# A change to a kernel

A Trainium2 kernel in raw Bass. Each change is traced through the code before it is run; then its result is given, and at the end why.

## The inputs

From the reference program:

~~~python
D_MODEL = 1024
BATCH = 1
SEQ = 512
DEPTH = 1
DEC_BATCH = 8
DEC_SEQ = 1
PAST_LEN = 2048
PAGE_SIZE = 128
HEAD_DIM = 64
MIX_WIDTH = D_MODEL
SGU_GROUPS = (MIX_WIDTH // 2) // HEAD_DIM
ATT_HEADS = (MIX_WIDTH // 2) // HEAD_DIM
SGU_WIDTH = SGU_GROUPS * HEAD_DIM
ATT_WIDTH = ATT_HEADS * HEAD_DIM
PROJ_COLS = 2 * SGU_WIDTH + 3 * ATT_WIDTH
CHUNK = 128
BLOCK = 128
DILATED_PATTERNS = ((128, 1), (512, 4), (2048, 16))
MAX_WINDOW = 2048
ROPE_THETA = 10000.0
N_EXPERT_GROUPS = 4
EXPERTS_PER_GROUP = 8
N_EXPERTS = N_EXPERT_GROUPS * EXPERTS_PER_GROUP
EXPERT_TOP_K = 2
D_EXPERT = 128
EPS = 1e-6
kernel_name = "hybrid_sgu_dilated_attn_hmoe_step"
_drawn_inputs = setup_inputs
def setup_inputs(seed: int = 0) -> dict:
    key = jax.random.key(seed)
    ks = jax.random.split(key, 20)
    f32 = jnp.float32
    nrm = lambda k, shape, scale: jax.random.normal(k, shape, f32) * scale
    buf = min(MAX_WINDOW, PAST_LEN)
    return {
        "x_prompt": nrm(ks[0], (BATCH, SEQ, D_MODEL), 1.0),
        "x_sample": nrm(ks[1], (DEC_BATCH, DEC_SEQ, D_MODEL), 1.0),
        "cache_win_k": nrm(ks[2], (DEPTH, DEC_BATCH, buf, ATT_HEADS, HEAD_DIM), 1.0),
        "cache_win_v": nrm(ks[3], (DEPTH, DEC_BATCH, buf, ATT_HEADS, HEAD_DIM), 1.0),
        "ln1_g": 1.0 + nrm(ks[4], (DEPTH, D_MODEL), 0.02),
        "w_in": nrm(ks[5], (DEPTH, D_MODEL, PROJ_COLS), D_MODEL ** -0.5),
        "sgu_norm_g": 1.0 + nrm(ks[6], (DEPTH, SGU_GROUPS, HEAD_DIM), 0.02),
        "sgu_w": nrm(ks[7], (DEPTH, SGU_GROUPS, CHUNK, CHUNK), CHUNK ** -0.5),
        "sgu_b": 1.0 + nrm(ks[8], (DEPTH, SGU_GROUPS, CHUNK), 0.02),
        "w_out": nrm(ks[9], (DEPTH, MIX_WIDTH, D_MODEL), MIX_WIDTH ** -0.5),
        "ln2_g": 1.0 + nrm(ks[10], (DEPTH, D_MODEL), 0.02),
        "w_router_group": nrm(ks[11], (DEPTH, D_MODEL, N_EXPERT_GROUPS), D_MODEL ** -0.5),
        "b_router_group": nrm(ks[12], (DEPTH, N_EXPERT_GROUPS), 0.01),
        "w_router_expert": nrm(ks[13], (DEPTH, D_MODEL, N_EXPERTS), D_MODEL ** -0.5),
        "b_router_expert": nrm(ks[14], (DEPTH, N_EXPERTS), 0.01),
        "w_gate": nrm(ks[15], (DEPTH, N_EXPERTS, D_MODEL, D_EXPERT), D_MODEL ** -0.5),
        "w_up": nrm(ks[16], (DEPTH, N_EXPERTS, D_MODEL, D_EXPERT), D_MODEL ** -0.5),
        "w_down": nrm(ks[17], (DEPTH, N_EXPERTS, D_EXPERT, D_MODEL), D_EXPERT ** -0.5),
        "lnf_g": 1.0 + nrm(ks[18], (D_MODEL,), 0.02),
    }
def setup_inputs(seed=0):
    import zlib
    import numpy as np
    out = dict(_drawn_inputs(seed))
    spreads = {}
    factors = {'sgu_norm_g': 2.786, 'ln2_g': 2.704, 'b_router_expert': 5.683, 'lnf_g': 2.908}
    for name, (base, spread) in spreads.items():
        noise = np.random.default_rng([zlib.crc32(name.encode()), seed]).standard_normal(out[name].shape)
        drawn = base * np.exp(spread * noise) if base else spread * noise
        out[name] = __import__('jax').numpy.asarray(drawn.astype(out[name].dtype))
    for name, factor in factors.items():
        out[name] = (out[name] * factor).astype(out[name].dtype)
    return out
~~~

## The kernel

This version passes the check below. Parts that the changes do not touch are left out, as marked.

~~~python
from contextlib import ExitStack
import numpy as np
import concourse.bass as bass
# ... lines 4 to 9 stand in the diff
P = 128
D = 1024
KD = D // P
SEQ = 512
NS = 8
NT = SEQ // P + 1
HEADS, HD = 8, 64
W = HEADS * HD
PAST = 2048
DILATIONS = (1, 4, 16)
NPAT = len(DILATIONS)
NG, EPG = 4, 8
NE = NG * EPG
FE = 128
CAP = 64
PAIRS = NE // 2
ROUNDS = -(-(SEQ + NS) // CAP)
TOTAL = ROUNDS * PAIRS
# ... lines 28 to 31 left out
FAR = 1.0e6
# ... lines 33 to 36 left out
C_IOTA = C_LTRI + P
C_M100 = C_IOTA + TOTAL
C_ECODE = C_M100 + EPG
C_VAL = C_ECODE + NE
# ... lines 41 to 47 stand in the diff
def constants():
    c = np.zeros((P, C_END), np.float32)
    r = np.arange(P)
    c[:, C_IDENT:C_IDENT + P] = np.eye(P)
# ... lines 52 to 67 left out
    c[:, C_IOTA:C_IOTA + TOTAL] = np.arange(TOTAL)
    c[:, C_M100:C_M100 + EPG] = np.arange(EPG) - 100
    c[:, C_ECODE:C_ECODE + NE] = 1024 * np.arange(NE)
    for k in range(2):
        for t in range(NT):
            at = C_VAL + 2 * (k * NT + t)
            c[:, at] = t * P + r + 1
            c[:, at + 1] = k * ROWS + t * P + r + 1
    bh = np.arange(NS * HEADS)
# ... lines 77 to 82 stand in the diff
TILES = range(NT)
UNITS = [("q", t) for t in TILES] + [("k", 0)]
for _t in range(1, NT):
    UNITS += [("k", _t), ("bq", _t - 1)]
# ... lines 87 to 91 left out
UNIT = {u: n for n, u in enumerate(UNITS)}
# ... lines 93 to 97 left out
    return scalar, sum((u[0] in BY_SCALAR) == scalar for u in UNITS[:n + 1])
TURNS = [("h", 2 * t + c) for t in range(NT) for c in range(2)]
TURNS += [("q", t) for t in range(NT - 1)] + [("k", t) for t in range(NT - 1)]
# ... lines 101 to 106 stand in the diff
                  ("u", 1), ("pv", 4), ("pv", 5), ("u", 2), ("pv", 6), ("u", 3), ("pv", 7), ("u", 4)]:
    FILL += [(_kind, _t, part) for part in range(NPAT if _kind == "pv" else KD)]
def fill_of(n):
    return FILL[len(FILL) * n // len(TASKS):len(FILL) * (n + 1) // len(TASKS)]
def finished_in(n):
    return [(kind, t) for kind, t, part in fill_of(n) if kind != "pv" and part == KD - 1]
def build(nc, x_prompt, x_sample, cache_k, cache_v, ln1_g, w_in, sgu_g, sgu_wt, sgu_w, sgu_bt, sgu_b,
# ... lines 114 to 117 left out
    with ExitStack() as ctx:
        def sb(name, shape, dt=F32):
            return ctx.enter_context(nc.sbuf_tensor(name, shape, dt))
        def sem(name):
            return ctx.enter_context(nc.semaphore(name))
        x = sb("x", [P, NT, D])
        hT = sb("hT", [P, KD, SEQ + NS])
        wring = sb("wring", [P, 2, KD * W])
        att = sb("att", [P, 4096])
        vring = sb("vring", [P, 3072])
        h2T = sb("h2T", [P, KD, P])
        gain = sb("gain", [P, D])
        gv = sb("gv", [P, 512])
        big = sb("big", [P, 4 * 6144])
        ident = sb("ident", [P, P])
# ... lines 133 to 139 stand in the diff
        negm = sb("negm", [P, 32])
        den = sb("den", [P, 32])
        stat = sb("stat", [P, 72])
        epsc = sb("epsc", [P, 1])
        flag = sb("flag", [P, 1], I32)
        def cut(base, at, *shape):
            n = int(np.prod(shape))
            v = base[:, at:at + n]
            if len(shape) == 2:
                return v.rearrange("p (a b) -> p a b", a=shape[0])
            if len(shape) == 3:
                return v.rearrange("p (a b c) -> p a b c", a=shape[0], b=shape[1])
            return v
        m100 = small[:, 0:EPG]
        ecode = small[:, EPG:EPG + NE]
        o = EPG + NE
        val = small[:, o:o + 4 * NT].rearrange("p (a v) -> p a v", v=2)
# ... lines 157 to 162 stand in the diff
        qn = cut(big, 4608, 2, W)
        qs = cut(big, 5632, W)
        kn = cut(big, 6144, NT, W)
        vn = cut(big, 8704, NT, W)
        kring = cut(big, 11264, 2, NPAT, W)
        prod = cut(big, 14336, NPAT, W)
        ptm = cut(big, 11264, NPAT, NS, NS * HEADS)
        masked = cut(big, 12800, W)[0:NS * HEADS]
        diag = cut(big, 13312, NS * HEADS)[0:NS * HEADS]
        own = cut(big, 13376, NS * HEADS)[0:NS]
        attn = cut(big, 15872, 4, W)
        sqt = cut(big, 17920, W)
        hbuf = cut(big, 15872, 2, D)
        vv = cut(big, 18432, NT, W)
        uu = cut(big, 20992, NT, W)
        cos = cut(big, 23552, NT, HD)
        sin = cut(big, 23552 + NT * HD, NT, HD)
        bcol = cut(big, 24192, HEADS)
        w00 = cut(big, 24200, HEADS)[0:NS]
        b0 = cut(big, 24208, HEADS)[0:NS]
        ew = big[:, :].rearrange("p (s m e n) -> p s m e n", s=4, m=3, e=2)
# ... lines 184 to 186 left out
        yrow = cut(wring[:, 1, :], 0, 2, D)
        sg = cut(wring[:, 1, :], 2048, 2, 2 * CAP)
        hid = cut(wring[:, 1, :], 2048 + 256, 2, 2 * CAP)
        idxg = wring[:, 1, 2560:2562].bitcast(I32)
        idxs = wring[:, 1, 2562:2564].bitcast(I32)
        s_sb = cut(att, 0, 2, 512)
        p_sb = cut(att, 1024, 2, 512)
        pt_sb = cut(att, 2048, 2, 512)
        qb = cut(att, 3072, 2, 512)
        rtmp = cut(att, 0, W)
        vr = cut(vring, 0, 2, NPAT, W)
        selb = cut(vring, 0, NS, P)
        h2n = cut(vring, 0, 2, D)
        wt = h2T
        gvb = gv[:, 0:W]
        sall = gv[0:NS * HEADS, 0:NPAT * P + 1]
        at = [0]
        def route(*shape):
            n = int(np.prod(shape))
# ... lines 206 to 212 stand in the diff
        gpick = route(NT, NG)
        gidx = route(NT)
        lmul = route(NT, NE)
        sel = route(NT, EPG)
        sel2 = route(NT, EPG)
        pickt = route(NT, EPG)
        m12 = route(2, NT)
        i12 = route(2, NT)
        o12 = route(2 * NT, EPG)
        ex = route(NT)
        gates = route(2, NT)
        O = route(2, NT, NE)
        M = route(NT, NE)
# ... lines 226 to 237 stand in the diff
        gain_in = sem("gain_in")
        ident_in, rope_in, mask_in, consts_in, selb_in, gv_in, wt_in, wt_mask = [
            sem(n) for n in ("ident_in", "rope_in", "mask_in", "consts_in", "selb_in", "gv_in", "wt_in", "wt_masked")]
        w_loaded = [sem(f"w_loaded{i}") for i in range(7)]
        k_in = [sem(f"k_in{i}") for i in range(2)]
        v_in = [sem(f"v_in{i}") for i in range(2)]
        squares, h_ready = sem("squares"), sem("h_ready")
        tp_ready, tp_free = sem("tp_ready"), sem("tp_free")
        acc_ready, free_d, free_a = sem("acc_ready"), sem("acc_free_vector"), sem("acc_free_scalar")
        q_ready, k_ready = sem("q_ready"), sem("k_ready")
        s_ready, masked_s, exp_done, p_turned, pt_copied, pv_done, o_done = [
            sem(n) for n in ("s_ready", "masked_s", "exp_done", "p_turned", "pt_copied", "pv_done", "o_done")]
        ones_set, eps_set, rooted = sem("ones_set"), sem("eps_set"), sem("rooted")
        prods, sums = sem("prods"), sem("sums")
        self_s, st_ready, sall_ready, sexp, sp_ready, stb_ready, ptm_zeroed, ptm_ready, sample_pv, heads_masked, fin_ready, fin_copied = [
            sem(n) for n in ("self_s", "st_ready", "sall_ready", "sexp", "sp_ready", "stb_ready", "ptm_zeroed", "ptm_ready",
                             "sample_pv", "heads_masked", "fin_ready", "fin_copied")]
        va_ready, sgu_s_ready = sem("va_ready"), sem("sgu_s_ready")
        sq2, h2_ready, r_done = sem("sq2"), sem("h2_ready"), sem("router_done")
        h2w = [sem(f"h2_written{t}") for t in range(NT)]
        dv = sem("vector_step")
        gexp_in, gexp, eexp_in, eexp = sem("gexp_in"), sem("gexp"), sem("eexp_in"), sem("eexp")
# ... lines 260 to 266 stand in the diff
        turned, xt_copied, gu_done, silu_done, hid_done, down_done, y_half_d, y_half_a = [
            sem(n) for n in ("turned", "xt_copied", "gate_up_done", "silu_done", "hid_done", "down_done", "y_half_d", "y_half_a")]
        rows_ready, out_k, out_v, out_s, y_out = sem("rows_ready"), sem("out_k"), sem("out_v"), sem("out_s"), sem("y_out")
        rows_in = [sem(f"rows_in{t}") for t in range(NT)]
        mixed, sq3, y_ready = sem("mixed"), sem("sq3"), sem("y_ready")
# ... lines 272 to 275 left out
        gate_v = [w[0].rearrange("e (p k) f -> p e (k f)", k=KD) for w in (w_gate, w_up)]
        down_v = w_down[0].rearrange("e p n -> p e n")
# ... lines 278 to 282 left out
                eng.wait_ge(free_a if scalar else free_d, count)
        def left(eng, unit):
            scalar, count = evacuated(UNIT[unit])
# ... lines 286 to 295 stand in the diff
            sp.dma_start(x[:, 0, :], xp[0]).then_inc(x_in[0], 16)
            for t in range(1, NT - 1):
                sp.dma_start(x[:, t, :], xp[t]).then_inc(x_in[t], 16)
            sp.dma_start(x[0:NS, NT - 1, :], xs).then_inc(x_in[NT - 1], 16)
            def load_w(n):
# ... lines 301 to 303 left out
                if n < 5:
                    at = GROUP_AT[W_ORDER[n]]
                    src = w_in_v[:, :, at:at + W]
                else:
                    src = w_out_v[:, :, (n - 5) * W:(n - 4) * W]
                sp.dma_start(dst, src).then_inc(w_loaded[n], 16)
            def load_k(b):
                if b >= 2:
                    sp.wait_ge(prods, b - 1)
                for p_, dil in enumerate(DILATIONS):
                    src = cache_k[0, b, PAST - P * dil:PAST:dil].rearrange("j h d -> j (h d)")
                    sp.dma_start(kring[:, b % 2, p_, :], src).then_inc(k_in[b % 2], 16)
            def load_v(b):
# ... lines 317 to 320 left out
                for p_, dil in enumerate(DILATIONS):
                    src = cache_v[0, b, PAST - P * dil:PAST:dil].rearrange("j h d -> j (h d)")
                    sp.dma_start(vr[:, b % 2, p_, :], src).then_inc(v_in[b % 2], 16)
# ... lines 324 to 338 left out
                load_v(b)
            load_w(6)
            sp.wait_ge(masked_s, len(TASKS))
# ... lines 342 to 348 stand in the diff
            sp.wait_ge(tp_ready, TURN[("sgu", NT - 1)] + 1)
# ... lines 350 to 380 stand in the diff
        def _(pool):
            nc.gpsimd.memset(epsc[:], EPS).then_inc(eps_set, 1)
            nc.gpsimd.memset(ones[:], 1.0).then_inc(ones_set, 1)
            pool.wait_ge(wt_in, 16)
            nc.gpsimd.affine_select(out=wt[:, :, :], in_=wt[:, :, :], compare_op=ALU.is_ge, fill=0.0, base=0,
                                    pattern=[[0, HEADS], [1, P]], channel_multiplier=-1).then_inc(wt_mask, 1)
            kp = k_prompt.rearrange("a b (t p) h d -> (a b p) t (h d)", p=P)
            vp = v_prompt.rearrange("a b (t p) h d -> (a b p) t (h d)", p=P)
            for b in range(NS):
# ... lines 390 to 397 left out
                nc.gpsimd.tensor_tensor(
                    prod[:, :, :], kring[:, b % 2],
                    qb[:, b % 2, :].unsqueeze(1).to_broadcast([P, NPAT, W]), ALU.mult).then_inc(prods, 1)
# ... lines 401 to 407 left out
            for t in range(NT):
                pool.wait_ge(h2_ready, t + 1)
                pool.dma_start(h2_dram[t * P:t * P + rows_of(t), :], h2n[0:rows_of(t), t % 2, :]).then_inc(h2w[t], 16)
# ... lines 411 to 415 left out
            pool.wait_ge(tab_ready, 1)
            def gather(n, b, first=False):
                if not first:
                    pool.wait_ge(turned, n - 1)
                nc.gpsimd.tensor_copy(idxg[:, b:b + 1], tab[:, bass.ds(n, 1)]).then_inc(gidx_copied, 1)
# ... lines 421 to 425 left out
            def scatter(n, b):
                pool.wait_ge(y_half_d, n + 1)
                pool.wait_ge(y_half_a, n + 1)
                nc.gpsimd.tensor_copy(idxs[:, b:b + 1], tab[:, bass.ds(n + TOTAL, 1)]).then_inc(sidx_copied, 1)
                pool.wait_ge(sidx_copied, n + 1)
                nc.gpsimd.indirect_dma_start(
                    out=y2_dram, out_offset=bass.IndirectOffsetOnAxis(ap=idxs[:, b:b + 1], axis=0),
# ... lines 433 to 445 left out
                for b in range(2):
                    pool.wait_ge(y_landed[b], 8 * last)
            work(0, PAIRS)
# ... lines 449 to 454 stand in the diff
                pool.wait_ge(s_, n_)
        @block.scalar
        def _(act):
# ... lines 458 to 461 left out
            act.dma_start(selb[0:NS], const[0:NS, C_SELB:C_END].rearrange("p (b n) -> p b n", b=NS)).then_inc(selb_in, 16)
# ... lines 463 to 465 left out
            act.dma_start(ltri[:, :], const[:, C_LTRI:C_LTRI + P]).then_inc(consts_in, 16)
            act.dma_start(iota[:, :], const[:, C_IOTA:C_IOTA + TOTAL]).then_inc(consts_in, 16)
            act.dma_start(small[:, :], const[:, C_M100:C_SELB]).then_inc(consts_in, 16)
# ... lines 469 to 473 left out
            def turn(unit, dst):
# ... lines 475 to 477 left out
                src = tp[n % 2][:, 0:4 * m].rearrange("p (c m) -> p c m", c=4)
                nc.scalar.activation(dst, src, ACT.Copy).then_inc(tp_free, 1)
            def cols(t):
                return slice(t * P, t * P + rows_of(t))
            def root(sem_, count, v):
                act.wait_ge(sem_, count)
                nc.scalar.activation(v, v, ACT.Sqrt, bias=epsc[0:v.shape[0], :]).then_inc(rooted, 1)
            act.wait_ge(eps_set, 1)
            def square(t):
# ... lines 487 to 490 left out
                nc.scalar.activation(hbuf[0:n, t % 2, :], x[0:n, t, :], ACT.Square, scale=D ** -0.5,
                                     accum_out=stat[0:n, t:t + 1]).then_inc(squares, 1)
# ... lines 493 to 502 left out
            def copy_unit(unit, dst):
                n = UNIT[unit]
                act.wait_ge(acc_ready, n + 1)
                nc.scalar.activation(dst, acc[n % 2][0:dst.shape[0], 0:W], ACT.Copy).then_inc(free_a, 1)
# ... lines 507 to 530 left out
            for n in range(len(TASKS)):
# ... lines 532 to 536 left out
                if n == 2:
                    act.wait_ge(sall_ready, 1)
                    nc.scalar.activation(sall, sall, ACT.Exp, bias=stat[0:64, 11:12],
                                         accum_out=stat[0:64, 12:13]).then_inc(sexp, 1)
# ... lines 541 to 549 left out
            def square2(t):
# ... lines 551 to 556 left out
                nc.scalar.activation(h2n[0:n, t % 2, :], x[0:n, t, :], ACT.Square, scale=D ** -0.5,
                                     accum_out=stat[0:n, 16 + t:17 + t]).then_inc(sq2, 1)
# ... lines 559 to 580 left out
            def silu(n, b):
                act.wait_ge(gu_done, n + 1)
                bank = (ptb, ovb)[b]
                src = bank[:, 0:4 * CAP].rearrange("p (e m c) -> p e m c", e=2, m=2)[:, :, 0, :]
                nc.scalar.activation(sg[:, b].rearrange("p (e c) -> p e c", e=2), src, ACT.Silu).then_inc(silu_done, 1)
            def copy_y(n, b, first=False):
# ... lines 587 to 589 left out
                bank = (acc, tp)[b]
                nc.scalar.activation(yrow[:, b, 512:1024], bank[1][:, :], ACT.Copy).then_inc(y_half_a, 1)
# ... lines 592 to 606 left out
                        copy_xt(n + 1, (n + 1) % 2)
                    copy_y(n, n % 2)
            work(0, PAIRS)
            act.wait_ge(flag_ready, 1)
# ... lines 611 to 622 stand in the diff
            def step(ins):
                steps[0] += 1
                ins.then_inc(dv, 1)
                dve.wait_ge(dv, steps[0])
            V = nc.vector
            def rsqrt(y, v, w):
                step(V.tensor_scalar(w.bitcast(I32), v.bitcast(I32), 1, None, ALU.logical_shift_right))
                step(V.tensor_scalar(y.bitcast(I32), w.bitcast(I32), -1.0, float(0x5F3759DF), ALU.mult, ALU.add))
                for _ in range(3):
                    step(V.tensor_tensor(w, y, y, ALU.mult))
                    step(V.scalar_tensor_tensor(out=w, in0=w, scalar=-0.5, in1=v, op0=ALU.mult, op1=ALU.mult))
                    step(V.scalar_tensor_tensor(out=y, in0=w, scalar=1.5, in1=y, op0=ALU.add, op1=ALU.mult))
            dve.wait_ge(gain_in, 16)
            for t in range(NT):
                n = rows_of(t)
                dve.wait_ge(rooted, t + 1)
                step(V.reciprocal(stat[0:n, 5 + t:6 + t], stat[0:n, t:t + 1]))
                V.scalar_tensor_tensor(out=hbuf[0:n, t % 2, :], in0=x[0:n, t, :], scalar=stat[0:n, 5 + t:6 + t],
                                       in1=gain[0:n, :], op0=ALU.mult, op1=ALU.mult).then_inc(h_ready, 1)
            def rope(kind, t):
                u = UNIT[(kind, t)]
                n = rows_of(t)
                dst = kn[0:n, t] if kind == "k" else (qn[0:n, t % 2] if t < NT - 1 else qs[0:n])
                z = acc[u % 2][0:n, 0:W].rearrange("p (h n) -> p h n", h=HEADS)
                d3 = dst.rearrange("p (h n) -> p h n", h=HEADS)
                t3 = rtmp[0:n].rearrange("p (h n) -> p h n", h=HEADS)
# ... lines 649 to 656 left out
                V.tensor_tensor(t3[:, :, half:HD], z[:, :, 0:half], tb(sin, half, HD), ALU.mult).then_inc(free_d, 1)
                dve.wait_ge(free_d, evacuated(u)[1])
                V.tensor_tensor(dst, dst, rtmp[0:n], ALU.add).then_inc(q_ready if kind == "q" else k_ready, 1)
                dve.wait_ge(q_ready if kind == "q" else k_ready, t + 1)
            def sum_prod(b):
                dve.wait_ge(prods, b + 1)
                V.tensor_reduce(sT[:, :, b * HEADS:(b + 1) * HEADS],
                                prod[:, :, :].rearrange("p a (h n) -> p a h n", h=HEADS), AX, ALU.add).then_inc(sums, 1)
# ... lines 665 to 673 left out
            V.tensor_reduce(stat[0:NS, 32:40], pr.rearrange("p (h n) -> p h n", h=HEADS), AX, ALU.add).then_inc(self_s, 1)
            def add_mask(n):
# ... lines 676 to 680 left out
                V.tensor_tensor_reduce(out=s_sb[:, n % 2, 0:width], in0=sbk[n % 2][:, 0:width],
                                       in1=mask[:, (3 - i) * P:4 * P], scale=-SCALE, scalar=3.0e38,
                                       op0=ALU.add, op1=ALU.min, accum_out=negm[:, n:n + 1]).then_inc(masked_s, 1)
            def scale_o(n):
# ... lines 685 to 688 left out
                V.tensor_scalar(attn[:, i, h * HD:(h + 1) * HD], ovb[:, 0:HD], den[:, n:n + 1], None,
                                ALU.mult).then_inc(o_done, 1)
            def va(t):
# ... lines 692 to 706 left out
                V.tensor_tensor(dst, dst, gvb[0:n], ALU.mult).then_inc(va_ready, 1)
# ... lines 708 to 720 left out
            R = NS * HEADS
            def sample_scores():
# ... lines 723 to 729 left out
                V.tensor_scalar(stat[0:R, 11:12], stat[0:R, 13:14], -1.0, None, ALU.mult).then_inc(sall_ready, 1)
            def sample_probs():
# ... lines 732 to 735 left out
                V.tensor_scalar(diag, ident[0:R, 0:R], sall[:, NPAT * P:], None, ALU.mult).then_inc(sp_ready, 1)
            def sample_columns():
# ... lines 738 to 743 left out
                V.tensor_copy(own, tp[1][0:NS, NPAT * R:(NPAT + 1) * R]).then_inc(ptm_ready, 1)
# ... lines 745 to 760 left out
            V.tensor_tensor(us, us, tmp8, ALU.mult).then_inc(sgu_s_ready, 1)
            def mix(j):
                u = UNIT[("mix", j)]
                dve.wait_ge(acc_ready, u + 1)
                for g in range(2):
                    cols_ = slice((2 * j + g) * HD, (2 * j + g + 1) * HD)
                    src = acc[u % 2][:, g * 256:(g + 1) * 256].rearrange("p (t n) -> p t n", t=4)
# ... lines 768 to 772 left out
            V.tensor_tensor(h8(masked), h8(tp[0][0:R, :]), g8(hm), ALU.mult).then_inc(heads_masked, 1)
            for j in range(4):
                mix(j)
            for t in range(NT):
                n = rows_of(t)
                for half in range(2):
# ... lines 779 to 781 left out
                    ins = V.tensor_tensor(xh, xh, acc[u % 2][0:n, :], ALU.add)
                    ins.then_inc(free_d, 1)
# ... lines 784 to 786 left out
                dve.wait_ge(rooted, NT + t + 1)
                step(V.reciprocal(stat[0:n, 16 + t:17 + t], stat[0:n, 16 + t:17 + t]))
                V.scalar_tensor_tensor(
# ... lines 790 to 792 left out
                    op0=ALU.mult, op1=ALU.mult).then_inc(h2_ready, 1)
# ... lines 794 to 809 left out
            step(V.tensor_tensor(gpick, over_r(m100[:, 0:NG]), over_t(gidx, NG), ALU.is_equal))
            og = gpick.unsqueeze(3).to_broadcast([P, NT, NG, EPG])
            le4 = L[:, :, NG:NG + NE].rearrange("p t (g e) -> p t g e", g=NG)
            lm4 = lmul.rearrange("p t (g e) -> p t g e", g=NG)
            step(V.tensor_tensor(lm4, le4, og, ALU.mult))
            step(V.tensor_reduce(sel, lmul.rearrange("p t (g e) -> p t e g", g=NG), AX, ALU.add))
            for k, s_ in enumerate((sel, sel2)):
                ok = o12[:, k * NT:(k + 1) * NT, :]
                step(V.tensor_reduce(m12[:, k, :], s_, AX, ALU.max))
                step(V.tensor_tensor(pickt, s_, over_t(m12[:, k, :], EPG), ALU.is_ge))
                step(V.tensor_tensor(pickt, pickt, over_r(m100), ALU.mult))
                step(V.tensor_reduce(i12[:, k, :], pickt, AX, ALU.min))
                step(V.tensor_tensor(ok, over_r(m100), over_t(i12[:, k, :], EPG), ALU.is_equal))
                if k == 0:
                    step(V.scalar_tensor_tensor(out=sel2, in0=ok, scalar=NEG, in1=sel, op0=ALU.mult, op1=ALU.add))
            V.tensor_tensor(ex, m12[:, 1, :], m12[:, 0, :], ALU.subtract).then_inc(eexp_in, 1)
            for k in range(2):
                ins = V.tensor_tensor(
# ... lines 828 to 834 stand in the diff
            step(V.tensor_scalar(gp, ex, 1.0, None, ALU.add))
            step(V.tensor_tensor(gp, gp, gsum, ALU.mult))
            step(V.reciprocal(gates[:, 0, :], gp))
            step(V.tensor_tensor(gates[:, 1, :], gates[:, 0, :], ex, ALU.mult))
            dve.wait_ge(ranks, 1)
            pre = acc[0][:, 0:NT * NE].rearrange("p (t n) -> p t n", t=NT)
            step(V.tensor_tensor(X, pre, over_r(ecode), ALU.add))
            for k in range(2):
                ins = V.tensor_tensor(OX[:, k * NT:(k + 1) * NT, :], O[:, k], X, ALU.mult)
            step(ins)
            step(V.tensor_reduce(rk, OX, AX, ALU.add))
# ... lines 846 to 850 left out
            step(V.tensor_scalar(pr_, xi, 11, None, ALU.logical_shift_right))
            V.tensor_tensor(r1, lo, hi, ALU.add)
            step(V.scalar_tensor_tensor(out=r4, in0=rd, scalar=float(PAIRS), in1=pr_, op0=ALU.mult, op1=ALU.add))
# ... lines 854 to 861 stand in the diff
                step(ins)
                for v in range(2):
                    ins = V.tensor_tensor(val_q[:, :, v, a:b], val_q[:, :, v, a:b],
# ... lines 865 to 875 stand in the diff
            def hidden(n, b):
                dve.wait_ge(silu_done, n + 1)
                bank = (ptb, ovb)[b]
                up = bank[:, 0:4 * CAP].rearrange("p (e m c) -> p e m c", e=2, m=2)[:, :, 1, :]
                V.tensor_tensor(hid[:, b].rearrange("p (e c) -> p e c", e=2),
                                sg[:, b].rearrange("p (e c) -> p e c", e=2), up, ALU.mult).then_inc(hid_done, 1)
            def copy_y(n, b, first=False):
# ... lines 883 to 885 left out
                V.tensor_copy(yrow[:, b, 0:512], (acc, tp)[b][0][:, :]).then_inc(y_half_d, 1)
# ... lines 887 to 892 left out
                    for j in range(4):
                        hidden(i + j, j % 2)
                        copy_y(i + j, j % 2)
# ... lines 896 to 905 stand in the diff
                step(V.scalar_tensor_tensor(out=xt, in0=rows[0:n, t, 0], scalar=gates[0:n, 0, t:t + 1], in1=xt,
# ... lines 907 to 917 stand in the diff
            def turns(unit, parts):
                n = TURN[unit]
                if n >= 2:
                    pe.wait_ge(tp_free, n - 1)
                m = parts[0].shape[0]
                for c, src in enumerate(parts):
                    ins = T.transpose(tp[n % 2][:, c * m:(c + 1) * m], src, ident[0:m, 0:m])
                ins.then_inc(tp_ready, 1)
# ... lines 926 to 928 left out
            for t in range(NT):
                pe.wait_ge(h_ready, t + 1)
                for c in range(2):
                    turns(("h", 2 * t + c), quarter(hbuf[0:rows_of(t), t % 2, :], c * 512))
            def project(unit):
                kind, t = unit
                u, n = UNIT[unit], rows_of(t)
                pe.wait_ge(w_loaded[W_ORDER.index(kind)], 16)
                pe.wait_ge(tp_free, 2 * (t + 1))
# ... lines 938 to 940 left out
            def part_of(unit, k):
                kind, t = unit
                u, n = UNIT[unit], rows_of(t)
                ins = T.matmul(acc[u % 2][0:n, 0:W], hT[:, k, t * P:t * P + n],
                               wg[:, W_ORDER.index(kind) % 2, k, :], start=k == 0, stop=k == KD - 1)
                if k == KD - 1:
                    ins.then_inc(acc_ready, 1)
            def broadcast_q(b):
# ... lines 949 to 953 left out
                T.matmul(acc[u % 2][:, 0:W], selb[0:NS, b, :], qs[0:NS], start=True, stop=True).then_inc(acc_ready, 1)
# ... lines 955 to 968 left out
            def scores(n):
                i, h = TASKS[n]
                if n == 0:
                    pe.wait_ge(tp_free, TURN[("k", 3)] + 1)
# ... lines 973 to 977 left out
            def turn_p(n):
# ... lines 979 to 981 left out
                for j in range(TASKS[n][0] + 1):
                    ins = T.transpose(ptb[:, j * P:(j + 1) * P], p_sb[:, n % 2, j * P:(j + 1) * P], ident[:, :])
                ins.then_inc(p_turned, 1)
            def pv(n):
# ... lines 986 to 991 left out
                for j in range(i + 1):
                    ins = T.matmul(ovb[:, 0:HD], pt_sb[:, n % 2, j * P:(j + 1) * P],
                                   vv[:, j, h * HD:(h + 1) * HD], start=j == 0, stop=j == i)
                ins.then_inc(pv_done, 1)
            R = NS * HEADS
            def turn_scores():
# ... lines 998 to 1002 left out
                T.matmul(tp[0][0:R, 384:392], bindT, stat[0:NS, 32:40], start=True, stop=True).then_inc(st_ready, 1)
            def turn_probs():
# ... lines 1005 to 1007 left out
                T.matmul(tp[1][0:NS, NPAT * R:(NPAT + 1) * R], bind, diag, start=True, stop=True).then_inc(stb_ready, 1)
            def sample_values(b, p_):
# ... lines 1010 to 1013 left out
                ins = T.matmul(tp[0][0:R, :], ptm[:, p_, b, :], vr[:, b % 2, p_, :], start=b + p_ == 0, stop=False)
                if p_ == NPAT - 1:
                    ins.then_inc(sample_pv, 1)
# ... lines 1017 to 1039 left out
            T.matmul(tp[0][0:R, :], own, vv[0:NS, NT - 1, :], start=False, stop=True).then_inc(sample_pv, 1)
            def mix(j):
                u = UNIT[("mix", j)]
                free_wait(pe, u)
                for g in range(2):
                    ins = T.matmul(acc[u % 2][:, g * 256:(g + 1) * 256], wt[:, 2 * j + g, :],
                                   vn[:, 0:4, (2 * j + g) * HD:(2 * j + g + 1) * HD], start=True, stop=True)
                ins.then_inc(acc_ready, 1)
# ... lines 1048 to 1053 left out
            for c in range(4):
                ins = T.matmul(ovb[:, c * NS:(c + 1) * NS], masked[:, c * P:(c + 1) * P], bind, start=True, stop=True)
            ins.then_inc(fin_ready, 1)
# ... lines 1057 to 1063 left out
            def router(t):
                n = rows_of(t)
                pe.wait_ge(tp_free, TURN[("h2", 2 * t + 1)] + 1)
                for k in range(KD):
                    ins = T.matmul(ptb[0:n, t * 36:(t + 1) * 36], h2T[:, k, 0:n], wr[:, k, :],
                                   start=k == 0, stop=k == KD - 1)
                ins.then_inc(r_done, 1)
            def h2_turns(t):
                pe.wait_ge(h2_ready, t + 1)
                for c in range(2):
                    turns(("h2", 2 * t + c), quarter(h2n[0:rows_of(t), t % 2, :], c * 512))
                router(t)
            pe.wait_ge(tp_free, TURN[("sgu", NT - 1)] + 1)
            for t in range(NT):
                n = rows_of(t)
                for half in range(2):
# ... lines 1080 to 1084 left out
                    for k in range(KD):
                        ins = T.matmul(acc[u % 2][0:n, :], hT[:, k, t * P:t * P + n], wg[:, (5 + half) % 2, k, :],
                                       start=k == 0, stop=k == KD - 1)
                    ins.then_inc(acc_ready, 1)
                if t >= 1:
                    h2_turns(t - 1)
# ... lines 1091 to 1117 stand in the diff
                    ins = T.transpose(sbk[k // 4][:, (k % 4) * P:(k % 4 + 1) * P], xg[:, b, k * P:(k + 1) * P], ident[:, :])
# ... lines 1119 to 1125 stand in the diff
                    for m in range(2):
                        out = bank[:, (2 * e + m) * CAP:(2 * e + m + 1) * CAP]
                        for k in range(KD):
                            ins = T.matmul(out, ew[:, j, m, e, k * P:(k + 1) * P],
                                           xgT[:, b, k * P + e * CAP:k * P + (e + 1) * CAP],
                                           start=k == 0, stop=k == KD - 1)
                ins.then_inc(gu_done, 1)
# ... lines 1133 to 1138 stand in the diff
                for e in range(2):
                    for half in range(2):
                        ins = T.matmul((acc, tp)[b][half][e * CAP:(e + 1) * CAP, :], hid[:, b, e * CAP:(e + 1) * CAP],
                                       ew[:, j, 2, e, half * 512:(half + 1) * 512], start=True, stop=True)
                ins.then_inc(down_done, 1)
            def work(first, last):
                turn_x(first, 0)
                if first == 0:
                    for n in range(4):
                        gate_up(n, n)
# ... lines 1149 to 1155 stand in the diff
                        gate_up(i + j, j)
                        turn_x(i + (j + 1), (j + 1) % 2)
                        down(i + j, j)
                for j in range(4):
                    gate_up(last - 4 + j, j)
                    if j < 3:
                        turn_x(last - 3 + j, (j + 1) % 2)
                    down(last - 4 + j, j)
# ... lines 1164 to 1176 stand in the diff
    a = {k: np.asarray(v) for k, v in inputs.items()}
    sgu_w = a["sgu_w"][0]
    feeds = {
# ... lines 1180 to 1184 left out
        "sgu_bt": a["sgu_b"][0].T, "sgu_b0": a["sgu_b"][0, :, 0],
        "w_out": a["w_out"], "ln2_g": a["ln2_g"].reshape(-1),
        "w_router": np.concatenate([a["w_router_group"][0], a["w_router_expert"][0]], 1).reshape(P, KD, NG + NE),
# ... lines 1188 to 1191 left out
    outs = [("y_prompt", (1, SEQ, D)), ("y_sample", (NS, 1, D)),
            ("k_prompt", (1, 1, SEQ, HEADS, HD)), ("v_prompt", (1, 1, SEQ, HEADS, HD)),
            ("k_sample", (1, NS, 1, HEADS, HD)), ("v_sample", (1, NS, 1, HEADS, HD)),
            ("sgu_v_sample", (1, NS, 1, HEADS, HD))]
# ... lines 1196 to 1206 left out
~~~

## The check

Each version is built for the chip and then run in the instruction-level simulator with its race detector on. The run must end, and the outputs must be finite and agree with the reference within bounds. A version can fail by a data race, a semaphore race, a deadlock, NaN or inf, wrong values, a read of memory that it has not written, or a refusal by the build. The simulator fills memory that was never written with NaN and refuses most reads of bytes that still belong to an earlier tile. The race detector takes semaphore waits and drains, with what follows from them, as order. Queue order serves between TensorE's matmuls and transposes, except in the row-tile case below; on another engine it does not order a compute instruction's write after an earlier compute instruction's read, whatever the distance. It also counts as data races, when nothing orders them, two engines on one PSUM bank and 32-partition quadrant, reads included; two matmuls from different row tiles of one tiling mode into one bank and quadrant; and two Pool instructions in which different Q7 cores both read or both write the same 16 partitions, the cores being counted from each operand's start partition. A wait on an engine's compute instruction covers its earlier compute instructions. Most reads of SBUF or PSUM bytes last written under another tensor's name are refused, padding included.

## Change 1, to the kernel above

~~~diff
--- before.py
+++ after.py
@@ -4,6 +4,7 @@
 from concourse import mybir
 F32 = mybir.dt.float32
 I32 = mybir.dt.int32
+F16 = mybir.dt.float16
 ALU = mybir.AluOpType
 ACT = mybir.ActivationFunctionType
 AX = mybir.AxisListType.X
@@ -41,7 +42,8 @@
 C_HM = C_VAL + 4 * NT
 C_BIND = C_HM + HEADS
 C_BINDT = C_BIND + NS
-C_SELB = C_BINDT + NS * HEADS
+C_VALID = C_BINDT + NS * HEADS
+C_SELB = C_VALID + 1
 C_END = C_SELB + NS * P
 def rows_of(t):
     return P if t < NT - 1 else NS
@@ -77,6 +79,7 @@
     c[bh, C_HM + bh % HEADS] = 1
     c[bh, C_BIND + bh // HEADS] = 1
     c[bh // HEADS, C_BINDT + bh] = 1
+    c[:NS, C_VALID] = 1
     for b in range(NS):
         c[b, C_SELB + b * P:C_SELB + (b + 1) * P] = 1
     return c
@@ -101,6 +104,7 @@
 TURNS += [("att", t) for t in range(NT - 1)] + [("sgu", t) for t in range(NT)]
 TURNS += [("h2", 2 * t + c) for t in range(NT) for c in range(2)]
 TURN = {u: n for n, u in enumerate(TURNS)}
+LAST_ORDER = [NT - 1] + list(range(NT - 1))
 TASKS = [(i, h) for i in range(4) for h in range(HEADS)]
 FILL = []
 for _kind, _t in [("v", 1), ("v", 2), ("v", 3), ("v", 4), ("pv", 0), ("pv", 1), ("u", 0), ("pv", 2), ("pv", 3),
@@ -133,7 +137,7 @@
         ones = sb("ones", [P, P])
         ltri = sb("ltri", [P, P])
         iota = sb("iota", [P, TOTAL])
-        small = sb("small", [P, EPG + NE + 4 * NT + HEADS + NS + NS * HEADS])
+        small = sb("small", [P, EPG + NE + 4 * NT + HEADS + NS + NS * HEADS + 1])
         sT = sb("sT", [P, NPAT, NS * HEADS])
         wr = sb("wr", [P, KD, NG + NE])
         rbias = sb("rbias", [P, NG + NE])
@@ -157,6 +161,7 @@
         o += 4 * NT
         hm, bind = small[0:NS * HEADS, o:o + HEADS], small[0:NS * HEADS, o + HEADS:o + HEADS + NS]
         bindT = small[0:NS, o + HEADS + NS:o + HEADS + NS + NS * HEADS]
+        in_samples = small[:, o + HEADS + NS + NS * HEADS:]
         qT = cut(big, 0, 4, SEQ)
         kT = cut(big, 2048, 4, SEQ)
         mask = cut(big, 4096, 512)
@@ -206,7 +211,7 @@
             v = cut(att, at[0], *shape)
             at[0] += n
             return v
-        onehot_p = route(2 * NT, P)
+        onehot_p = route(NT * P).bitcast(F16).rearrange("p (a b) -> p a b", a=2 * NT)
         L = route(NT, NG + NE)
         gmax, gsum, gp = route(NT), route(NT), route(NT)
         ge = route(NT, NG)
@@ -226,12 +231,11 @@
         X = route(NT, NE)
         OX = route(2 * NT, NE)
         rk, rm, r1, r2, r3, r4, rk2, rk3 = [route(2 * NT) for _ in range(8)]
-        over = route(NE)
         table = route(2 * TOTAL)
         tabtmp = route(2 * PAIRS * (ROUNDS - 1))
         assert at[0] <= 4096
         tab = table.bitcast(I32)
-        val_q = cut(vring, 0, 2 * NT, 2, TOTAL)
+        val_q = cut(vring[:, :].bitcast(F16), 0, 2 * NT, 2, TOTAL)
         banks = [ctx.enter_context(nc.psum_tensor(f"bank{i}", [P, 512], F32)) for i in range(8)]
         acc, tp, sbk, ptb, ovb = banks[0:2], banks[2:4], banks[4:6], banks[6], banks[7]
         x_in = [sem(f"x_in{t}") for t in range(NT)]
@@ -260,7 +264,8 @@
         picks, ranks, onehots, tabs, tab_ready, flag_ready, cnt_ready = [
             sem(n) for n in ("picks", "ranks", "onehots", "tabs", "tab_ready", "flag_ready", "cnt_ready")]
         zeroed = sem("zeroed")
-        e_in = [sem(f"expert_in{i}") for i in range(4)]
+        gu_in = [sem(f"gate_up_in{i}") for i in range(4)]
+        down_in = [sem(f"down_in{i}") for i in range(4)]
         gidx_copied, sidx_copied = sem("gidx_copied"), sem("sidx_copied")
         x_landed = [sem(f"x_landed{i}") for i in range(2)]
         y_landed = [sem(f"y_landed{i}") for i in range(2)]
@@ -286,10 +291,11 @@
             eng.wait_ge(free_a if scalar else free_d, count)
         def bcast_rows(src, rows=P):
             return src.partition_broadcast(rows)
-        def expert_loads(sp, slot, pair):
+        def gate_up_loads(sp, slot, pair):
             for m in range(2):
-                sp.dma_start(ew[:, slot, m], gate_v[m][:, bass.ds(pair, 2), :]).then_inc(e_in[slot], 16)
-            sp.dma_start(ew[:, slot, 2], down_v[:, bass.ds(pair, 2), :]).then_inc(e_in[slot], 16)
+                sp.dma_start(ew[:, slot, m], gate_v[m][:, bass.ds(pair, 2), :]).then_inc(gu_in[slot], 16)
+        def down_load(sp, slot, pair):
+            sp.dma_start(ew[:, slot, 2], down_v[:, bass.ds(pair, 2), :]).then_inc(down_in[slot], 16)
         block = ctx.enter_context(nc.Block())
         @block.sync
         def _(sp):
@@ -342,7 +348,8 @@
             sp.wait_ge(s_ready, len(TASKS))
             sp.wait_ge(self_s, 1)
             sp.wait_ge(prods, NS)
-            expert_loads(sp, 0, 0)
+            gate_up_loads(sp, 0, 0)
+            down_load(sp, 0, 0)
             sp.wait_ge(sums, NS)
             sp.wait_ge(acc_ready, UNIT[("mix", 3)] + 1)
             sp.wait_ge(sgu_s_ready, 1)
@@ -350,31 +357,38 @@
             sp.wait_ge(out_k, 32)
             sp.wait_ge(out_s, 16)
             sp.wait_ge(fin_ready, 1)
-            expert_loads(sp, 1, 2)
-            expert_loads(sp, 2, 4)
+            gate_up_loads(sp, 1, 2)
+            down_load(sp, 1, 2)
+            gate_up_loads(sp, 2, 4)
+            down_load(sp, 2, 4)
             sp.wait_ge(out_v, 32)
-            expert_loads(sp, 3, 6)
+            gate_up_loads(sp, 3, 6)
+            down_load(sp, 3, 6)
             with sp.Fori(4, PAIRS - 3, 4) as i:
                 for j in range(4):
+                    sp.wait_ge(gu_done, i + (j - 3))
+                    gate_up_loads(sp, j, i * 2 + 2 * j)
                     sp.wait_ge(down_done, i + (j - 3))
-                    expert_loads(sp, j, i * 2 + 2 * j)
+                    down_load(sp, j, i * 2 + 2 * j)
             sp.wait_ge(flag_ready, 1)
             more = sp.value_load(flag[0:1, 0:1], min_val=0, max_val=1)
             with sp.If(more > 0):
                 with sp.Fori(PAIRS, TOTAL - PAIRS + 1, PAIRS) as r:
                     with sp.Fori(0, PAIRS - 3, 4) as i:
                         for j in range(4):
+                            sp.wait_ge(gu_done, r + i + (j - 3))
+                            gate_up_loads(sp, j, i * 2 + 2 * j)
                             sp.wait_ge(down_done, r + i + (j - 3))
-                            expert_loads(sp, j, i * 2 + 2 * j)
+                            down_load(sp, j, i * 2 + 2 * j)
             sp.wait_ge(rows_ready, 1)
             rows = big[:, 0:2 * NT * D].rearrange("p (t k n) -> p t k n", t=NT, k=2)
-            for t in range(NT):
+            for t in LAST_ORDER:
                 n = rows_of(t)
                 for k in range(2):
                     at = k * ROWS + t * P
                     sp.dma_start(rows[0:n, t, k], y2_dram[at:at + n, :]).then_inc(rows_in[t], 16)
-            for t in range(NT):
-                sp.wait_ge(y_ready, t + 1)
+            for i, t in enumerate(LAST_ORDER):
+                sp.wait_ge(y_ready, i + 1)
                 sp.dma_start(yp[t] if t < NT - 1 else ys, x[0:rows_of(t), t, :]).then_inc(y_out, 16)
             sp.wait_ge(y_out, 16 * NT)
         @block.gpsimd
@@ -449,6 +463,7 @@
             pool.wait_ge(flag_ready, 1)
             more = pool.value_load(flag[0:1, 0:1], min_val=0, max_val=1)
             with pool.If(more > 0):
+                pool.wait_ge(tab_ready, 2)
                 work(PAIRS, TOTAL)
             pool.drain().then_inc(rows_ready, 1)
             for s_, n_ in ((out_k, 32), (out_v, 32), (out_s, 16)):
@@ -611,12 +626,12 @@
             more = act.value_load(flag[0:1, 0:1], min_val=0, max_val=1)
             with act.If(more > 0):
                 work(PAIRS, TOTAL)
-            for t in range(NT):
+            for i, t in enumerate(LAST_ORDER):
                 n = rows_of(t)
-                act.wait_ge(mixed, t + 1)
+                act.wait_ge(mixed, i + 1)
                 nc.scalar.activation(hT[0:n, :, 0:P], x[0:n, t, :].rearrange("p (k n) -> p k n", k=KD), ACT.Square, scale=D ** -0.5,
                                      accum_out=stat[0:n, 24 + t:25 + t]).then_inc(sq3, 1)
-                root(sq3, t + 1, stat[0:n, 24 + t:25 + t])
+                root(sq3, i + 1, stat[0:n, 24 + t:25 + t])
         @block.vector
         def _(dve):
             steps = [0]
@@ -828,7 +843,8 @@
                     O[:, k].rearrange("p t (g e) -> p t g e", g=NG), og,
                     o12[:, k * NT:(k + 1) * NT, :].unsqueeze(2).to_broadcast([P, NT, NG, EPG]), ALU.mult)
             step(ins)
-            V.tensor_tensor(M, O[:, 0], O[:, 1], ALU.add).then_inc(picks, 1)
+            step(V.tensor_tensor(M, O[:, 0], O[:, 1], ALU.add))
+            V.tensor_scalar(M[:, NT - 1, :], M[:, NT - 1, :], in_samples, None, ALU.mult).then_inc(picks, 1)
             dve.wait_ge(gexp, 1)
             step(V.tensor_reduce(gsum, ge, AX, ALU.add))
             dve.wait_ge(eexp, 1)
@@ -854,8 +870,7 @@
             dve.wait_ge(h2w[NT - 1], 16)
             dve.wait_ge(h2w[NT - 2], 16)
             V.tensor_tensor(onehot_p, over_r(iota[:, 0:P], 2 * NT), over_t(r1, P), ALU.is_equal)
-            last_tab = 0
-            for part, (a, b) in enumerate(((0, PAIRS), (PAIRS, TOTAL))):
+            def tables(part, a, b, bank):
                 m = b - a
                 for v in range(2):
                     ins = V.tensor_tensor(val_q[:, :, v, a:b], over_r(iota[:, a:b], 2 * NT), over_t(r4, m), ALU.is_equal)
@@ -865,11 +880,12 @@
                                           val[:, :, v:v + 1].to_broadcast([P, 2 * NT, m]), ALU.mult)
                 ins.then_inc(onehots, 1)
                 dve.wait_ge(tabs, part + 1)
-                src = tp[part][:, 0:2 * m].rearrange("p (v n) -> p v n", v=2)
+                src = bank[:, 0:2 * m].rearrange("p (v n) -> p v n", v=2)
                 tt = tabtmp[:, 0:2 * m].rearrange("p (v n) -> p v n", v=2)
                 step(V.tensor_scalar(tt, src, 0.0, FAR, ALU.is_equal, ALU.mult))
                 dst = tab.rearrange("p (v n) -> p v n", v=2)[:, :, a:b]
                 V.scalar_tensor_tensor(out=dst, in0=src, scalar=-1.0, in1=tt, op0=ALU.add, op1=ALU.add).then_inc(tab_ready, 1)
+            tables(0, 0, PAIRS, tp[0])
             dve.wait_ge(cnt_ready, 1)
             step(V.tensor_reduce(rk[:, 0:1], acc[1][:, 256:256 + NE], AX, ALU.max))
             V.tensor_scalar(flag[:, :], rk[:, 0:1], float(CAP), None, ALU.is_gt).then_inc(flag_ready, 1)
@@ -896,10 +912,11 @@
             work(0, PAIRS)
             more = dve.value_load(flag[0:1, 0:1], min_val=0, max_val=1)
             with dve.If(more > 0):
+                tables(1, PAIRS, TOTAL, tp[1])
                 work(PAIRS, TOTAL)
             rows = big[:, 0:2 * NT * D].rearrange("p (t k n) -> p t k n", t=NT, k=2)
             dve.wait_ge(gain_in, 48)
-            for t in range(NT):
+            def add_rows(t):
                 n = rows_of(t)
                 xt = x[0:n, t, :]
                 dve.wait_ge(rows_in[t], 32)
@@ -907,11 +924,19 @@
                                             op0=ALU.mult, op1=ALU.add))
                 V.scalar_tensor_tensor(out=xt, in0=rows[0:n, t, 1], scalar=gates[0:n, 1, t:t + 1], in1=xt,
                                        op0=ALU.mult, op1=ALU.add).then_inc(mixed, 1)
-                dve.wait_ge(mixed, t + 1)
-                dve.wait_ge(rooted, 2 * NT + t + 1)
+            def final_norm(i, t):
+                n = rows_of(t)
+                xt = x[0:n, t, :]
+                dve.wait_ge(mixed, i + 1)
+                dve.wait_ge(rooted, 2 * NT + i + 1)
                 step(V.reciprocal(stat[0:n, 24 + t:25 + t], stat[0:n, 24 + t:25 + t]))
                 V.scalar_tensor_tensor(out=xt, in0=xt, scalar=stat[0:n, 24 + t:25 + t], in1=gain[0:n, :],
                                        op0=ALU.mult, op1=ALU.mult).then_inc(y_ready, 1)
+            add_rows(LAST_ORDER[0])
+            for i in range(1, NT):
+                add_rows(LAST_ORDER[i])
+                final_norm(i - 1, LAST_ORDER[i - 1])
+            final_norm(NT - 1, LAST_ORDER[NT - 1])
         @block.tensor
         def _(pe):
             T = nc.tensor
@@ -1091,27 +1116,25 @@
             h2_turns(NT - 1)
             pe.wait_ge(picks, 1)
             left(pe, ("out", 2 * NT - 1))
-            for t in range(NT):
-                n = rows_of(t)
-                out = acc[0][:, t * NE:(t + 1) * NE]
-                for e in range(t):
-                    T.matmul(out, ones[:, :], M[:, e, :], start=e == 0, stop=False)
-                ins = T.matmul(out, ltri[0:n, :], M[0:n, t, :], start=t == 0, stop=True)
-            for t in range(NT):
-                n = rows_of(t)
-                ins2 = T.matmul(acc[1][:, 256:256 + NE], ones[0:n, :], M[0:n, t, :], start=t == 0, stop=t == NT - 1)
+            ins = T.matmul(acc[0][:, 0:NT * NE], ltri[:, :], M[:, :, :], start=True, stop=False)
+            for t in range(NT - 1):
+                later = NT - 1 - t
+                ins = T.matmul(acc[0][:, (t + 1) * NE:NT * NE], ones[:, :],
+                               M[:, t:t + 1, :].to_broadcast([P, later, NE]), start=False, stop=t == NT - 2)
             ins.then_inc(ranks, 1)
-            ins2.then_inc(cnt_ready, 1)
-            for part, (a, b) in enumerate(((0, PAIRS), (PAIRS, TOTAL))):
+            def table_sums(part, a, b):
                 m = b - a
                 pe.wait_ge(onehots, part + 1)
-                if part == 0:
-                    pe.wait_ge(tp_free, len(TURNS))
                 for kt in range(2 * NT):
                     n = rows_of(kt % NT)
                     ins = T.matmul(tp[part][:, 0:2 * m], onehot_p[0:n, kt, :], val_q[0:n, kt, :, a:b],
                                    start=kt == 0, stop=kt == 2 * NT - 1)
                 ins.then_inc(tabs, 1)
+            for t in range(NT):
+                ins = T.matmul(acc[1][:, 256:256 + NE], ones[:, :], M[:, t, :], start=t == 0, stop=t == NT - 1)
+            ins.then_inc(cnt_ready, 1)
+            pe.wait_ge(tp_free, len(TURNS))
+            table_sums(0, 0, PAIRS)
             def turn_x(n, b):
                 pe.wait_ge(x_landed[b], gathered(n, b))
                 for k in range(KD):
@@ -1119,7 +1142,7 @@
                 ins.then_inc(turned, 1)
             def gate_up(n, j, first=False):
                 b = j % 2
-                pe.wait_ge(e_in[j], weights(n, j))
+                pe.wait_ge(gu_in[j], 2 * weights(n, j))
                 pe.wait_ge(xt_copied, n + 1)
                 bank = (ptb, ovb)[b]
                 for e in range(2):
@@ -1133,6 +1156,7 @@
             def down(n, j, first=False):
                 b = j % 2
                 pe.wait_ge(hid_done, n + 1)
+                pe.wait_ge(down_in[j], weights(n, j))
                 if not first:
                     pe.wait_ge(y_half_d, n - 1)
                     pe.wait_ge(y_half_a, n - 1)
@@ -1149,7 +1173,7 @@
                         turn_x(n + 1, (n + 1) % 2)
                         if n == 0:
                             pe.wait_ge(flag_ready, 1)
-                            pe.wait_ge(tab_ready, 2)
+                            pe.wait_ge(tab_ready, 1)
                         down(n, n, n < 2)
                 with pe.Fori(4 if first == 0 else first, last - 7, 4) as i:
                     for j in range(4):
@@ -1164,13 +1188,17 @@
             work(0, PAIRS)
             more = pe.value_load(flag[0:1, 0:1], min_val=0, max_val=1)
             with pe.If(more > 0):
+                pe.wait_ge(y_half_d, PAIRS)
+                pe.wait_ge(y_half_a, PAIRS)
+                table_sums(1, PAIRS, TOTAL)
+                pe.wait_ge(tab_ready, 2)
                 work(PAIRS, TOTAL)
 def scattered(n, b):
     return (n - b) * 8
 def gathered(n, b):
     return (n - b) * 8 + 16
 def weights(n, j):
-    return (n - j) * 12 + 48
+    return (n - j) * 4 + 16
 def kernel(**inputs):
     import concourse.bacc as bacc
     from concourse.bass_utils import run_bass_kernel_spmd
~~~

### Trace

1. The diff, in order.
 - `F16` is added. Constant column `C_VALID` (1 in rows 0..7) is added, `C_SELB` moves by one, and `small` grows by one column, viewed as `in_samples`.
 - `LAST_ORDER = [4,0,1,2,3]` is added.
 - `onehot_p` (in `att`) and `val_q` (in `vring`) become F16 views, and `over` goes.
 - `e_in[4]` becomes `gu_in[4]` and `down_in[4]`. The loads are split, with waits on `gu_done` and `down_done`.
 - SP, Activation and Vector run the tail in `LAST_ORDER`.
 - Pool gains `wait_ge(tab_ready, 2)` inside its `If`.
 - `M[:, 4, :]` is multiplied by `in_samples`.
 - `tables(part, ...)` becomes a function. Part 1 moves into Vector's `If`.
 - Vector's tail splits into `add_rows` and `final_norm`.
 - PE: rank sums in `acc[0]` are reformed, count sums in `acc[1]` follow `ranks`, and `table_sums(1)` on `tp[1]` moves into the `If`. `weights` becomes `(n - j) * 4 + 16`.

2. Space. The `sb` tensors, in fp32 columns: 5120+4160+8192+4096+3072+1024+1024+512+24576 = 51776. Then 3*128+144+141+192+288+36+32+32+72+1+1 gives 53099 columns, 212396 bytes. The limit is about 208 KiB. With each tensor rounded up to 32 bytes the total is 212480, so it fits. Four semaphores are added; the printed names come to about 116, under the 256 on the core, of which some are reserved.

3. `small`. The DMA `const[:, C_M100:C_SELB]` has width 8+32+20+8+8+64+1 = 141, and the tile is 141 wide. `in_samples` starts at column 140, width 1, legal as a per-partition scalar. The same DMA brings `m100`, which Vector reads earlier, so the bytes are there.

4. F16 views. `route(640)` gives 1280 halves = 10*128. `val_q` needs 10*2*144 = 2880 halves of 6144. Is precision lost? One-hots are 0 or 1. The first code reaches 640; the second adds `k * ROWS`, and `ROWS` stands in a left-out line. With about 520 to 640 rows the top is at most 1280, exact in fp16 (integers to 2048). Both matmul operands are F16 and the sum is fp32. `h2n` shares `vring`, but `h2w[4]`, `h2w[3]` and `ranks` are waited first. Closed.

5. Mask of `M`. Rows 8..127 of tile 4 may come from junk logits: can NaN times 0 survive? `O` is a product of `is_equal` results, finite whatever the logits, so `M` is finite and becomes 0 there. The write before it is a `step`, so the read-after-write is ordered. PE waits `picks`.

6. Rank sums. The first matmul writes `acc[0][:, 0:160]` with `start=True`. t=0 adds `ones^T M[0]` to blocks 1..4, t=1 adds `M[1]` to blocks 2..4, t=3 adds `M[3]` to block 4. Block t ends as `ltri^T M[t]` plus all earlier tiles, as before. The bits of all 160 columns are set, so `start=False` adds. The matmul with `stop=True` writes block 4 only; the Trainium skill (PSUM page) says `last_mm` has no observable effect on hardware. A 3-D moving operand with 2-D output already stands in `mix`. The count goes to another bank, and full-height `M` is right since the extra rows are 0.

7. Expert loads. Slot 0: pair 0 gives `gu_in` 32 and `down_in` 16; `weights(0,0)` = 16, doubled 32. For n=4: 64 and 32. For n=12: `weights` = 64, so 128 and 64, four uses per slot. Overwrite: at i=4, j=0 SP waits `gu_done >= 1`, meaning `gate_up(0)` is done, then `down_done >= 1`. At i=12, j=3 it waits 12, the last reader n=11. PE reaches `down(3)` without any of these loads, so no cycle. In a loop `2 * weights(...)` multiplies a register expression from the left; nothing printed rules on it.

8. First round. `down(0)` writes `acc` after `flag_ready`, so Vector has read `acc[1]`. `down(1)` writes `tp` after `tab_ready >= 1`, so `tp[0]` is read. `tp[1]` is no longer used for tables here. Closed.

9. `If` taken. PE waits `y_half_d` and `y_half_a` at 16, so both `tp` banks are evacuated. It then waits `onehots >= 2`, writes `tp[1][:, 0:256]`, raises `tabs` to 2, and waits `tab_ready >= 2`. Pool waits the same. Vector has finished its own `work(0, PAIRS)` by then. The order is complete on this path.

10. `If` not taken. Vector's helper is `steps[0] += 1`, `ins.then_inc(dv, 1)`, `dve.wait_ge(dv, steps[0])`. The count is a Python number fixed while the kernel is built. `tables(1, PAIRS, TOTAL, tp[1])` now stands under `with dve.If(more > 0):` and contains `step(ins)` and `step(V.tensor_scalar(tt, ...))`. Does anything restore the count on the other path? Say `steps[0]` is S before the `If`. Tracing the body makes it S+2. When the branch is skipped, `dv` stays at S. The first `step` in `add_rows(4)` has target S+3, and its instruction raises `dv` only to S+1. The lines from the `If` to `add_rows` are printed: no `Else`, no reset, no increment of `dv`. Vector would wait for ever. Before the change both parts ran ahead of the `If`, and the `If` held only `work`, whose printed `hidden` and `copy_y` use no `step`.

11. Which path do the inputs take? The flag is max count > `CAP` = 64. 520 tokens pick 2 experts each: 1040 picks over 32 experts, mean 32.5. Tokens are independent normals and router weights have almost equal norms. The bias spread is 0.01*5.683 = 0.057 against logits of spread about 2.7. The count of one expert has a spread near 5 or 6, so 64 lies more than five spreads out. The largest is expected in the forties. The flag is 0 and the branch is skipped.

12. Tail order. Activation waits `mixed >= i + 1`, and `root` raises `rooted` to 2*5+i+1, which `final_norm(i, t)` awaits before it overwrites `x`. `y_ready` counts i+1 for SP. The rows loads into `big` follow `rows_ready`, behind every `down`. The reordering itself is sound, but every increment of `mixed` lies behind the stuck wait of step 10.

13. Weighing. No earlier race or refusal shows. The `dv` count is wrong whenever the overflow branch is skipped, on every schedule, and these inputs skip it. After `add_rows(4)` issues its first instruction Vector stops. `mixed` then stays at 0, Activation waits on it, `y_ready` never comes, and SP waits. The forecast is a hang. It would pass only if some expert had more than 64 tokens.

Verdict before the run: it deadlocks (chance of passing: 5 in 100).

### Result

The version deadlocked.

~~~text
DeadlockException: Deadlock detected!
simulate(): machine quiescent with 20 timeline(s) still parked — deadlock:
  core 0 I-1351: parked on SemWait { wait: SyncWait { sync_type: semaphore, id: 213, ant_name: Some("mixed"), wait_mode: sem_ge_imm, wait_value: Some(1), wait_reg: None }, receive_overhead_ns: 8 }
  core 0 I-2227: parked on SemWait { wait: SyncWait { sync_type: semaphore, id: 168, ant_name: Some("vector_step"), wait_mode: sem_ge_imm, wait_value: Some(165), wait_reg: None }, receive_overhead_ns: 7 }
[cut]
~~~

## Trying a fix

Step 10 found this fault. The wait for `vector_step` to reach 165 is its target S+3 in the first `add_rows`, after the skipped branch's two steps; `mixed` >= 1 is Activation waiting behind it. Those two steps need a semaphore of their own, correct on both paths.

~~~diff
--- before.py
+++ after.py
@@ -265,4 +265,5 @@
             sem(n) for n in ("picks", "ranks", "onehots", "tabs", "tab_ready", "flag_ready", "cnt_ready")]
         zeroed = sem("zeroed")
+        table_step = sem("table_step")
         gu_in = [sem(f"gate_up_in{i}") for i in range(4)]
         down_in = [sem(f"down_in{i}") for i in range(4)]
@@ -875,5 +876,6 @@
                 for v in range(2):
                     ins = V.tensor_tensor(val_q[:, :, v, a:b], over_r(iota[:, a:b], 2 * NT), over_t(r4, m), ALU.is_equal)
-                step(ins)
+                ins.then_inc(table_step, 1)
+                dve.wait_ge(table_step, 2 * part + 1)
                 for v in range(2):
                     ins = V.tensor_tensor(val_q[:, :, v, a:b], val_q[:, :, v, a:b],
@@ -883,5 +885,6 @@
                 src = bank[:, 0:2 * m].rearrange("p (v n) -> p v n", v=2)
                 tt = tabtmp[:, 0:2 * m].rearrange("p (v n) -> p v n", v=2)
-                step(V.tensor_scalar(tt, src, 0.0, FAR, ALU.is_equal, ALU.mult))
+                V.tensor_scalar(tt, src, 0.0, FAR, ALU.is_equal, ALU.mult).then_inc(table_step, 1)
+                dve.wait_ge(table_step, 2 * part + 2)
                 dst = tab.rearrange("p (v n) -> p v n", v=2)[:, :, a:b]
                 V.scalar_tensor_tensor(out=dst, in0=src, scalar=-1.0, in1=tt, op0=ALU.add, op1=ALU.add).then_inc(tab_ready, 1)
~~~

`tables(0)` always raises `table_step` to 2, and only the branch awaits 3 and 4. `steps[0]` then counts unconditional instructions only, so `dv` matches it on both paths. Each wait still covers the earlier Vector instructions. One semaphore is added, and no SBUF. The remaining risk is the tail in `LAST_ORDER`, which has not yet run, and its waits on `mixed` and `rooted` trace cleanly. Chance of passing: 88 in 100.

The patched version passed the check.

The run confirms the cure where the overflow branch is skipped, and with it the tail in `LAST_ORDER`; the patched version was not run on a chip. The taken branch, where `table_step` goes from 2 to 4, is likely still unrun. That nothing else under the `If` calls `step` rests partly on left-out lines of `work`. The patch replaces two waits by two, adds no order and gives up no part of the change. No other printed place needs it.

## Why change 1 failed

The deciding rule comes from the code: `step` adds to `steps[0]` when the program is built, so that count must match the increments executed on every path. Before change 1 both table parts ran ahead of the `If`, unconditionally, and that kept the two counts equal.

A chip would hang too: nothing else printed increments `dv`, and the Trainium skill's page on debugging hangs names unsatisfiable semaphore waits as a cause.

The trace in hindsight. Step 10 decided it, with the right arithmetic, and the passing run bears it out. That the reported wait is the one in `add_rows` remains likely rather than shown, since the steps before it stand partly in left-out lines. Step 11's forecast that the overflow branch is skipped was an estimate; the deadlock agrees with it.

Step 4 guessed the size of `ROWS`, a left-out line, and step 7 left the register expression open; the patched version keeps both as they are and passes the simulator. The deadlock shows that the failing version did not take the branch of step 9, so its order rests on the trace alone. Step 12's reordered tail passes once the count is mended. The trace named no second fault, and none showed.

To carry over. When instructions that use a build-time running semaphore count move into a runtime `If`, compute the target of the first wait after the block on the skipped path, and check that the increments executed there reach it.
